# A change to a kernel

A Trainium2 kernel in raw Bass. Each change is traced through the code before it is run; then its result is given, and at the end why.

## The inputs

From the reference program:

~~~python
D_MODEL = 1024
BATCH = 1
SEQ = 512
DEPTH = 1
GRID_W = 64
CTX_LEN = 256
MIX_WIDTH = D_MODEL
FOURIER_HEAD_DIM = 64
FOURIER_WIDTH = MIX_WIDTH // 4
FOURIER_HEADS = FOURIER_WIDTH // FOURIER_HEAD_DIM
SSD_WIDTH = MIX_WIDTH - FOURIER_WIDTH
SSD_HEAD_DIM = 64
SSD_HEADS = SSD_WIDTH // SSD_HEAD_DIM
SSD_GROUPS = 4
SSD_STATE = 128
GROUP_STATE = SSD_GROUPS * SSD_STATE
CONV_WIDTH = 3
CHUNK = 128
D_FF = 2816
N_MOD = 9
MACARON_WEIGHT = 0.5
EPS = 1e-6
CONV_DIM = GROUP_STATE + SSD_WIDTH + GROUP_STATE
PROJ_WIDTH = FOURIER_WIDTH + SSD_WIDTH + CONV_DIM + 2 * SSD_HEADS
DEPTH_2 = 2
HEAD_DIM = 64
BLOCK = 128
ROPE_THETA = 10000.0
FOX_HEADS = 8
DSA_HEADS = 8
IDX_HEADS = 4
IDX_DIM = 64
DSA_TOPK_MAX = 256
RET_HEADS = 8
SWA_Q_HEADS = 8
SWA_KV_HEADS = 2
SWA_WINDOW = 128
N_BRANCH = 4
BRANCH_WIDTH = 8 * HEAD_DIM
N_IN = sum(COL_SIZES)
_drawn_inputs = setup_inputs
def setup_inputs(seed=0):
    out = dict(first_inputs(seed))
    for name, value in second_inputs(seed + 1).items():
        if name != "x":
            out[name + "_2"] = value
    return out
def setup_inputs(seed=0):
    import zlib
    import numpy as np
    out = dict(_drawn_inputs(seed))
    spreads = {}
    factors = {'conv_b': 2.938,
     'd_skip': 3.075,
     'forget_bias_2': 40.416,
     'ret_norm_2': 6.945,
     'attn_sinks_2': 97.107,
     'ffn_norm_2': 3.054,
     'conv_b_2': 5.849,
     'final_norm_2': 21.71}
    for name, (base, spread) in spreads.items():
        noise = np.random.default_rng([zlib.crc32(name.encode()), seed]).standard_normal(out[name].shape)
        drawn = base * np.exp(spread * noise) if base else spread * noise
        out[name] = jnp.asarray(drawn.astype(out[name].dtype))
    for name, factor in factors.items():
        out[name] = (out[name] * factor).astype(out[name].dtype)
    return out
~~~

## The kernel

This version passes the check below. Parts that the changes do not touch are left out, as marked.

~~~python
from contextlib import ExitStack
import numpy as np
import concourse.bass as bass
from concourse import mybir
F32 = mybir.dt.float32
F32R = mybir.dt.float32r
ALU = mybir.AluOpType
ACT = mybir.ActivationFunctionType
AX = mybir.AxisListType
D = 1024
L = 512
LC = 256
FF = 2816
NH = 12
# ... lines 15 to 18 left out
QA, KA, VA, FA, QB, KB, VB, QI, KI, WI, QC, KC, VC, GC, QD, KD, VD, GT = (
    0, 512, 1024, 1536, 1544, 2056, 2120, 2184, 2440, 2504, 2508, 3020, 3532, 4044, 4556, 5068, 5196, 5324)
def plan():
    s = []
    def fm(key, pieces):
        s.append((key, tuple(pieces), 0, 8, sum(p[3] for p in pieces)))
    def cols(key, name, i, at, n):
        for c in range(0, n, 128):
            fm(key, [(name, i, at + c, 128)])
    def tm(key, pieces):
        n = sum(p[3] for p in pieces)
        if 8 * n <= CAP:
            s.append((key, tuple(pieces), 0, 8, n))
        else:
            s.append((key, tuple(pieces), 0, 4, n))
            s.append((key, tuple(pieces), 4, 4, n))
    def ffn(n, g_name, g_at, u_name, u_at, d_name, i):
        for g in range(2):
            for j in range(11 * g, 11 * g + 11):
                fm(n, [(g_name, i, g_at + 128 * j, 128)])
                fm(n, [(u_name, i, u_at + 128 * j, 128)])
            for m in range(8):
                s.append((n, ((d_name, i, 128 * m, 128),), 11 * g, 6, 128))
                s.append((n, ((d_name, i, 128 * m, 128),), 11 * g + 6, 5, 128))
    ffn("ffn1", "ffn1_w_gate", 0, "ffn1_w_up", 0, "ffn1_w_down", 0)
    ffn("ffn1c", "ffn1_w_gate", 0, "ffn1_w_up", 0, "ffn1_w_down", 0)
    tm("dt", [("w_in", 0, DT0, 24)])
    tm("uf", [("w_in", 0, 0, 256)])
    cols("z", "w_in", 0, Z0, 768)
    tm("cdt", [("w_in", 0, DT0, 24)])
    cols("cxb", "w_in", 0, XS0, 1280)
    cols("xbc", "w_in", 0, C0, 1792)
    cols("wo", "w_out", 0, 0, 1024)
    ffn("ffn2", "ffn2_w_gate", 0, "ffn2_w_up", 0, "ffn2_w_down", 0)
# ... lines 53 to 61 stand in the diff
        tm("vbwf", [(w2, l, VB, 64), (w2, l, WI, 4), (w2, l, FA, 8)])
        cols("qa", w2, l, QA, 512)
# ... lines 64 to 82 stand in the diff
    return s
def offsets(stream):
    at, where, out = 0, {}, []
    for _, pieces, k0, nk, nc_ in stream:
# ... lines 87 to 90 left out
        out.append(where[k])
    return out, at
PAR = [("ada_b", 72), ("n1pre", 8), ("n1post", 8), ("mpre", 8), ("mpost", 8), ("n2pre", 8), ("n2post", 8),
# ... lines 94 to 149 left out
class Eng:
# ... lines 151 to 157 left out
    def do(self, fn, after=(), inc=True):
        self.wait(after)
        if not inc:
            fn(self.e)
            return None
        self.n += 1
        fn(self.e).then_inc(self.sem, 1)
        return (self.sem, self.n)
    def now(self):
        return (self.sem, self.n)
# ... lines 168 to 186 left out
class Ring:
    def __init__(self, aps):
        self.slots, self.i = [Slot(a) for a in aps], 0
    def take(self):
        for _ in self.slots:
            s = self.slots[self.i % len(self.slots)]
            self.i += 1
            if not s.out:
# ... lines 195 to 209 stand in the diff
def program(nc, WS, AW, XT, CT, FW, PR, CN, OUT):
    STREAM = plan()
    OFF, _ = offsets(STREAM)
    ctx = ExitStack()
    names = [0]
    def sbuf(stack, shape, dt=F32):
        names[0] += 1
        return stack.enter_context(nc.sbuf_tensor(f"b{names[0]}", shape, dt))
    with ctx:
        def sem(n):
            return ctx.enter_context(nc.semaphore(n))
        P = Eng(nc.tensor, sem("s_pe"))
        A = Eng(nc.scalar, sem("s_act"))
        V = Eng(nc.vector, sem("s_dve"))
        G = Eng(nc.gpsimd, sem("s_pool"))
        S = Eng(nc.sync, sem("s_sp"))
# ... lines 226 to 230 left out
        def dma(eng, out, in_, after=()):
            k = didx[0] % ND
            didx[0] += 1
            eng.wait([after, (dsem[k], dcount[k])] if dcount[k] else after)
            dcount[k] += 16
            eng.e.dma_start(out, in_).then_inc(dsem[k], 16)
            return (dsem[k], dcount[k])
# ... lines 238 to 241 left out
        HH = sbuf(ctx, [128, 8, L], F32R)
        HL = sbuf(ctx, [128, 8, L], F32R)
        par = sbuf(ctx, [128, NPAR])
        mod = sbuf(ctx, [128, 72, 2])
        gn = sbuf(ctx, [128, 9, 8])
        cc = sbuf(ctx, [128, 8, 2])
        io = sbuf(ctx, [128, 256])
        idr = sbuf(ctx, [128, 12], F32R)
        ident, ones = io[:, 0:128], io[:, 128:256]
        eps = sbuf(ctx, [128, 1])
        T = Ring([sbuf(ctx, [128, 512]) for _ in range(5)])
        TB = Ring([sbuf(ctx, [128, 512]) for _ in range(5)])
        PSt = [ctx.enter_context(nc.psum_tensor(f"ps{i}", [128, 512], F32)) for i in range(8)]
        PS = Ring(PSt[0:6])
        PY = Ring(PSt[6:8])
        def pv(name, i=0, n=1):
            return par[:, PAT[name] + i:PAT[name] + i + n]
        st = {"dma": 0, "split": 0, "use": 0}
        raw_tok, raw_free, split_tok, split_free = {}, [[] for _ in range(NR)], {}, [[] for _ in range(NS)]
        def pump_dma(limit):
            while st["dma"] < min(limit, len(STREAM)):
                c = st["dma"]
                _, _, _, nk, n = STREAM[c]
                k = c % NR
                S.wait(raw_free[k])
# ... lines 267 to 270 left out
        def pump_split(limit):
            while st["split"] < min(limit, len(STREAM)):
                c = st["split"]
                _, _, _, nk, n = STREAM[c]
# ... lines 275 to 285 left out
        def next_w(key):
            c = st["use"]
            assert STREAM[c][0] == key, (STREAM[c][0], key)
            st["use"] += 1
            _, _, k0, nk, n = STREAM[c]
            w = W()
            w.n, w.nk, w.k, w.k0 = n, nk, c % NS, k0
            pump_split(c + NS)
            w.tok = split_tok[c]
            w.hi = whi[w.k][:, 0:nk * n].rearrange("p (t n) -> p t n", t=nk)
            w.lo = wlo[w.k][:, 0:nk * n].rearrange("p (t n) -> p t n", t=nk)
            return w
        def done_w(w, tok):
            split_free[w.k] = [tok]
        def barrier():
            t = [e.now() for e in (P, A, V, G) if e.n] + [(dsem[k], dcount[k]) for k in range(ND) if dcount[k]]
# ... lines 302 to 307 stand in the diff
                a = after(k)
                for n, (u, v) in enumerate(((0, 0), (0, 1), (1, 0))):
# ... lines 310 to 315 stand in the diff
            while k < nk:
                w = next_w(key)
                t = mm3(b[:, 0:N], b.free, lambda i: (w.hi[:, i - k, :], w.lo[:, i - k, :]), src,
                        list(range(k, k + w.nk)), lambda i: [w.tok, rdy[i]], k == 0, k + w.nk == nk)
                done_w(w, t)
                k += w.nk
            return b, t
        def lin_fm(key, count, src, rdy, N, evac, nk=8):
            for m in range(count):
                b, t = fm_tile(key, nk, src, rdy, N)
                evac(m, b, t)
                yield
        def lin_tm(key, count, src, rdy, nb, evac):
            for c in range(count):
                banks, k = [PS.take() for _ in range(nb)], 0
                while k < 8:
                    w = next_w(key)
                    for tb in range(nb):
                        b = banks[tb]
                        t = mm3(b[:, 0:w.n], b.free,
                                lambda i: tuple(x[:, 128 * tb:128 * tb + 128] for x in src(i)),
                                lambda i: (w.hi[:, i - k, :], w.lo[:, i - k, :]), list(range(k, k + w.nk)),
                                lambda i: [w.tok, rdy[i]], k == 0, k + w.nk == 8)
                        if tb == nb - 1:
                            done_w(w, t)
                        if k + w.nk == 8:
                            evac(c, tb, b, t)
                    k += w.nk
                yield
# ... lines 345 to 348 left out
        class Norm:
            def __init__(self, N, n=8):
                self.b, self.N, self.n, self.i, self.held = PY.take(), N, n, 0, None
            def add(self, tile, tok):
# ... lines 353 to 397 left out
        def addnorm(dst, dtoks, tiles, toks, N, gain, nr, out):
            r, t = nr.finish()
            for i in range(8):
# ... lines 401 to 408 left out
                yield
        def src_of(hi, lo, N):
            return lambda k: (hi[:, k, 0:N], lo[:, k, 0:N])
        hsrc = src_of(HH, HL, L)
        d0 = dma(A, par[:, :], PR)
        d1 = dma(A, io[:, :], CN[:, 0:256])
        d2 = dma(A, X[:, :, :], XT.rearrange("p (t n) -> p t n", t=8))
        c_tok = [d1]
        e_tok = V.do(lambda e: e.memset(eps[:, :], 1e-6))
        i_tok = V.do(lambda e: e.tensor_copy(idr[:, :], io[:, 0:12]), [d1])
        m_tok = []
# ... lines 420 to 447 stand in the diff
            if half is None:
                f = lambda e: e.scalar_tensor_tensor(gn[:, i, :], s, 1.0, pv(gname, 0, 8), ALU.add, ALU.mult)
            else:
                f = lambda e: e.scalar_tensor_tensor(gn[:, i, :], s, half, pv(gname, 0, 8), ALU.mult, ALU.mult)
            return V.do(f, [mt[idx], d0])
        def shift(idx, which):
            return lambda i: mod[:, 8 * idx + i, which:which + 1]
        def gain(i):
            return lambda t: gn[:, i, t:t + 1]
        def parg(name, at=0):
            return lambda t: pv(name, at + t)
        def ffn(key, ph, Y, ytok, src, rdy, N, conv=None, norm=None):
            hh = sbuf(ph, [128, 11, N], F32R)
            hl = sbuf(ph, [128, 11, N], F32R)
            for g in range(2):
                hr = []
                for j in range(11):
                    jj = 11 * g + j
                    bg, tg = fm_tile(key, 8, src, rdy, N)
# ... lines 467 to 475 left out
                    else:
                        def taps(bb, tt, o, f):
                            w0, w1, w2 = (pv("cw2", conv * 132 + 44 * r + f) for r in range(3))
                            a = A.do(lambda e: e.activation(o[:, 0:N], bb[:, 0:N], ACT.Identity,
                                                            bias=pv("cb2", conv * 44 + f), scale=w2), [tt, o.free])
# ... lines 481 to 524 left out
        def conv_silu(out, b, t, ch, N, after):
            w0, w1, w2 = (pv("conv_w", 14 * r + ch) for r in range(3))
# ... lines 527 to 536 left out
        def turn(dst, src, nb, after):
            b = PS.take()
            for i in range(nb):
                p = P.do(lambda e: e.transpose(b[:, 128 * i:128 * i + 128], src[:, 128 * i:128 * i + 128], ident),
                         [after, b.free if i == 0 else None, c_tok], inc=(i == nb - 1))
            a = A.do(lambda e: e.activation(dst, b[:, 0:128 * nb].rearrange("p (i n) -> p i n", i=nb), ACT.Copy), [p])
            b.free = [a]
            return a, p
        def upto(strip, j, lo, n, ofs=0):
            at = 385 + lo - 128 * j + ofs
            return strip[:, at:at + n]
        pump_dma(NR)
# ... lines 549 to 555 stand in the diff
            barrier()
        cstk = ExitStack()
        CX = sbuf(cstk, [128, 8, LC])
        HC = sbuf(cstk, [128, 8, LC], F32R)
        LW = sbuf(cstk, [128, 8, LC], F32R)
        dcx = dma(A, CX[:, :, :], CT.rearrange("p (t n) -> p t n", t=8))
        cx = tiles_of(CX)
        rdyc = []
        ystk = ExitStack()
        yx, ytx = sbuf(ystk, [128, 8, L]), [None] * 8
        with ExitStack() as ph:
            ring = Ring([sbuf(ph, [128, 1024]) for _ in range(2)])
# ... lines 568 to 575 stand in the diff
                v = gains(*a_)
            m_tok = [v]
            barrier()
        toks, rdy = [], []
        with ExitStack() as ph:
            yc, ytc = sbuf(ph, [128, 8, LC]), [None] * 8
            hold = {}
            def side():
                yield from addnorm(x, [d2] * 8, tiles_of(yx), ytx, L, gain(1), nx, toks)
                yield from prenorm(x, toks, L, gain(2), shift(3, 0), [P.now()], rdy, HH, HL)
                hold["n"] = Norm(LC)
# ... lines 587 to 593 stand in the diff
        ystk.close()
        mx = ExitStack()
        h0 = sbuf(mx, [128, 2, 4, 192])
# ... lines 597 to 611 left out
        with ExitStack() as ph:
# ... lines 613 to 621 left out
            with ExitStack() as p2:
# ... lines 623 to 711 left out
                rdyc = []
# ... lines 713 to 715 left out
                barrier()
# ... lines 717 to 762 left out
            barrier()
# ... lines 764 to 781 left out
        state, arfree, gt_, ztoks, ybs = {}, [[None, None], [None, None]], {}, [None] * 6, {}
# ... lines 783 to 814 left out
        def u1(h, i):
            hp, hf, hb = h % 2, h, 12 + h
            lo, hi = 128 * i, 128 * i + 128
# ... lines 818 to 827 left out
            if i < 3:
                al = A.do(lambda e: e.activation(q[:, hi:512], ar[:, hp, 0, hi:512], ACT.Exp,
                                                 bias=nacol[:, i, hf:hf + 1]), [art, act_, q.free])
# ... lines 831 to 833 left out
        def u2(h, i):
            hf, hb = h, 12 + h
            lo, hi = 128 * i, 128 * i + 128
# ... lines 837 to 866 left out
        units = [(h, i) for h in range(NH) for i in range(4)]
# ... lines 868 to 881 left out
        rdy = [None] * 8
# ... lines 883 to 914 left out
        barrier()
        mx.close()
        cstk.close()
        with ExitStack() as ph:
# ... lines 919 to 929 left out
            barrier()
        with ExitStack() as ph:
# ... lines 932 to 938 left out
            barrier()
        for l in range(2):
            with ExitStack() as ph:
# ... lines 942 to 944 left out
                MG = sbuf(ph, [128, 8, L])
                yf = sbuf(ph, [128, 4, L])
                yh = sbuf(ph, [128, 4, L], F32R)
                yl = sbuf(ph, [128, 4, L], F32R)
                Q1, Q2 = sbuf(ph, [128, 4, L]), sbuf(ph, [128, 4, L])
                K1, V1 = sbuf(ph, [128, 4, L]), sbuf(ph, [128, 4, L])
                KB_, VB_ = sbuf(ph, [128, 2, L]), sbuf(ph, [128, 4, 76])
# ... lines 952 to 961 left out
                def rope(dst, toks_, free=None):
                    def ev(m, b, t):
                        q, r = T.take(), T.take()
                        a = A.do(lambda e: e.activation(q[:, :], b[:, :], ACT.Copy), [t, q.free])
                        for k in range(4):
                            o, i = 32 * k, 32 * (k ^ 1)
                            a = A.do(lambda e: e.activation(r[o:o + 32, :], b[i:i + 32, :], ACT.Copy), [r.free])
                        b.free = [a]
                        v = V.do(lambda e: e.tensor_tensor(q[:, :], q[:, :], cos, ALU.mult), [a, dc])
                        v2 = V.do(lambda e: e.tensor_tensor(r[:, :], r[:, :], sin, ALU.mult), [a])
                        v3 = V.do(lambda e: e.tensor_tensor(dst[:, m, :], r[:, :], q[:, :], ALU.add), [v, v2, free])
                        q.free = r.free = [v3]
                        toks_[m] = v3
                    return ev
                def keep(dst, toks_):
                    def ev(m, b, t):
                        toks_[m] = A.do(lambda e: e.activation(dst[:, m, :], b[:, :], ACT.Copy), [t])
                        b.free = [toks_[m]]
                    return ev
                def keep_tm(dst, toks_, w, free=None):
                    def ev(c, tb, b, t):
                        a = A.do(lambda e: e.activation(dst[:, tb, 256 * c:256 * c + w], b[:, 0:w], ACT.Copy),
                                 [t, free])
                        b.free = [a]
                        toks_.append(a)
                    return ev
                def heads(qT, kT, vt, q_tok, k_tok, v_tok, kof, vof, mask, spans, yt, yfree, extra=None, sink=None):
                    units = [(t, j, p_) for t in range(4) for j in range(4) for p_ in range(2)]
                    state, banks = {}, {}
                    def s1(u):
                        t, j, p_ = units[u]
                        h = 2 * t + p_
                        lo, hi = spans(j)
                        n = hi - lo
                        rows = slice(64 * p_, 64 * p_ + 64)
                        b = PS.take()
                        p = P.do(lambda e: e.matmul(b[:, 0:n], qT[rows, t, 128 * j:128 * j + 128],
                                                    kT[rows, kof(h), lo:hi], start=True, stop=(extra is None)),
                                 [q_tok[t], k_tok[kof(h)], b.free], inc=extra is None)
                        if extra is not None:
                            for k, row in enumerate((nFh, nFl)):
# ... lines 1003 to 1009 stand in the diff
                                                                  ALU.add, ALU.max, s[:, 0:1]), [p, mt_, Lg.free])
                        b.free = [v]
                        if sink is None:
                            v = V.do(lambda e: e.tensor_scalar(s[:, 1:2], s[:, 0:1], -1.0, None, ALU.mult), [v])
# ... lines 1014 to 1040 stand in the diff
                    def s3(u):
                        t, j, p_ = units[u]
                        h = 2 * t + p_
                        Pt, a, n, lo = state.pop(u)
                        if j == 0 and p_ == 0:
                            banks[t] = PY.take()
                        yb = banks[t]
                        nb = n // 128
                        for i in range(nb):
                            p = P.do(lambda e: e.matmul(
                                yb[64 * p_:64 * p_ + 64, 128 * j:128 * j + 128],
                                vt[:, lo // 128 + i, vof(h):vof(h) + 64], Pt[:, 128 * i:128 * i + 128],
                                start=(i == 0), stop=(i == nb - 1)),
                                [a, v_tok, yb.free if j == 0 else None], inc=(i == nb - 1))
                        Pt.free = [p]
# ... lines 1056 to 1072 stand in the diff
                        p = P.do(lambda e: e.matmul(b[:, 0:n], Q2[rows, h // 2, 128 * j:128 * j + 128],
                                                    KB_[rows, 0, 0:n], start=True, stop=True), [qit, kt[0], b.free])
                        q = TB.take()
                        a = A.do(lambda e: e.activation(q[:, 0:n], b[:, 0:n], ACT.Relu), [p, q.free])
                        b.free = [a]
                        if h == 0:
                            v = V.do(lambda e: e.tensor_scalar(sc[:, 0:n], q[:, 0:n], wi[:, j, 0:1], None, ALU.mult),
                                     [a, wit, sc.free])
                        else:
                            v = V.do(lambda e: e.scalar_tensor_tensor(sc[:, 0:n], q[:, 0:n], wi[:, j, h:h + 1],
# ... lines 1083 to 1092 stand in the diff
                    for r in range(16):
                        mx8 = top[:, 8 * (r % 2):8 * (r % 2) + 8]
                        v = V.do(lambda e: e.max(mx8, cur[:, 0:n]), [v])
                        v = V.do(lambda e: e.match_replace(cur[:, 0:n], mx8, cur[:, 0:n], -3e38), [v])
                        yield
                    m8t[j] = V.do(lambda e: e.tensor_scalar(m8[j][:, 0:n], cur[:, 0:n], -2e38, 8.0 * NEG,
                                                            ALU.is_gt, ALU.mult), [v])
                    yield
                def retention(yt, yfree, D0, D1):
                    units = [(h, i) for h in range(8) for i in range(4)]
                    state, banks, dhs = {}, {}, {}
                    ring = Ring([D0, D1])
                    def c1(u):
# ... lines 1106 to 1117 left out
                        s, tk = dhs[h]
# ... lines 1119 to 1124 left out
                    def c2(u):
                        h, i = units[u]
                        q, v, n = state.pop(u)
                        if i == 0 and h % 2 == 0:
                            banks[h // 2] = PY.take()
                        yb = banks[h // 2]
                        p = P.do(lambda e: e.matmul(yb[64 * (h % 2):64 * (h % 2) + 64, 128 * i:512],
                                                    V1[:, i, 64 * h:64 * h + 64], q[:, 0:n],
                                                    start=(i == 0), stop=(i == 3)), [v, vtt, yb.free])
                        q.free = [p]
# ... lines 1135 to 1141 stand in the diff
                        p = P.do(lambda e: e.matmul(b[:, :], blk[:, :], r[:, :], start=True, stop=True),
                                 [a, dc, b.free])
                        v = V.do(lambda e: e.tensor_tensor(d[:, :], r[:, :], b[:, :], ALU.subtract), [p, d.free])
                        b.free = [v]
                        a = A.do(lambda e: e.activation(r[:, :], d[:, :], ACT.Square), [v])
                        yield
                        b = PS.take()
                        p = P.do(lambda e: e.matmul(b[:, :], blk[:, :], r[:, :], start=True, stop=True), [a, b.free])
                        a = A.do(lambda e: e.activation(r[:, :], b[:, :], ACT.Sqrt, bias=eps[:, :]), [p])
                        b.free = [a]
                        v = V.do(lambda e: e.reciprocal(r[:, :], r[:, :]), [a])
                        yt[t] = V.do(lambda e: e.scalar_tensor_tensor(yf[:, t, :], d[:, :], pv("rn", 4 * l + t),
# ... lines 1154 to 1188 stand in the diff
                                         [v, mgt[mm]])
                                q.free = [v]
                            mgt[mm] = v
                            yield
                def take_y(yt):
                    out = [split(yh[:, t, :], yl[:, t, :], yf[:, t, :], [yt[t], y_free[0]]) for t in range(4)]
                    return out, [o for t in out for o in t]
                mgt, m8t, sel_p, y_free = [None] * 8, [None] * 4, [None], [None]
                flat_mg = MG[:, :, :].rearrange("p a b -> p (a b)")
# ... lines 1198 to 1202 left out
                qit, kt, vtt = [None] * 2, [None] * 2, []
# ... lines 1204 to 1206 left out
                def forget():
                    for i in range(4):
                        v = V.do(lambda e: e.scalar_tensor_tensor(
                            lf[:, i, :], VB_[:, i, 68:76], -1.0, pv("fb", 8 * l, 8), ALU.mult, ALU.subtract),
                            [vtt])
                    v = softplus(lf[:, :, :], [tmp[:, i, :, :] for i in range(4)], [v])
                    yield
                    b = PS.take()
                    for j in range(4):
                        p = P.do(lambda e: e.matmul(b[0:8, :], lf[:, j, :], upto(strip, j, 0, 512),
                                                    start=(j == 0), stop=(j == 3)),
                                 [v, dst_, b.free if j == 0 else None])
                    v = V.do(lambda e: e.tensor_scalar(nF, b[0:8, :], 8.0, None, ALU.mult), [p])
                    b.free = [v]
                    nft.append(split(nFh, nFl, nF, [v]))
# ... lines 1222 to 1268 stand in the diff
                def ev_w(m, b, t):
                    nt[m] = V.do(lambda e: e.tensor_tensor(X[:, m, :], X[:, m, :], b[:, :], ALU.add), [t, toks[m]])
                    b.free = [nt[m]]
                run(lin_fm("wo2", 8, hsrc, rdy, L, ev_w))
                toks, rdy = nt, []
                run(prenorm(x, toks, L, parg("fn", 8 * l), None, [P.now()], rdy, HH, HL))
                barrier()
            with ExitStack() as ph:
                Y, yt = sbuf(ph, [128, 8, L]), [None] * 8
                run(ffn("ffnb", ph, Y, yt, hsrc, rdy, L, conv=l))
# ... lines 1279 to 1283 left out
                barrier()
# ... lines 1285 to 1289 left out
        for i in range(8):
# ... lines 1291 to 1293 left out
            tk = dma(S, OUT[:, 512 * i:512 * i + 512], q[:, :], [v])
            q.free = [tk]
            ot.append(tk)
        S.wait(ot)
        assert st["use"] == len(STREAM)
def kernel(**inputs):
# ... lines 1300 to 1304 left out
    def cols(v, n):
        return v.reshape(n, 128).T
# ... lines 1307 to 1313 left out
    for (_, pieces, k0, nk, n), at in zip(stream, off):
# ... lines 1315 to 1323 left out
    par = {
        "ada_b": cols(g["ada_b"], 72), "n1pre": cols(g["ffn1_norm_pre"], 8), "n1post": cols(g["ffn1_norm_post"], 8),
        "mpre": cols(g["mix_norm_pre"], 8), "mpost": cols(g["mix_norm_post"], 8),
        "n2pre": cols(g["ffn2_norm_pre"], 8), "n2post": cols(g["ffn2_norm_post"], 8),
        "conv_w": cols(g["conv_w"], 42), "conv_b": cols(g["conv_b"], 14),
        "dskip": rep(g["d_skip"]), "ssdn": cols(g["ssd_norm"], 6),
        "c": cols(g["c"], 8), "cctx": cols(g["c_ctx"], 8),
        "dtb": rep(g["dt_bias"]), "alog": rep(g["a_log"]),
        "an": cols(g["attn_norm_2"], 16), "rn": cols(g["ret_norm_2"], 8), "fn": cols(g["ffn_norm_2"], 16),
        "cw2": cols(g["conv_w_2"], 264), "cb2": cols(g["conv_b_2"], 88), "fin": cols(g["final_norm_2"], 8),
        "sink": rep(g["attn_sinks_2"]), "fb": rep(g["forget_bias_2"]),
    }
    pr = _np.concatenate([par[k] for k, _ in PAR], axis=1)
# ... lines 1337 to 1343 stand in the diff
    args = [nc.dram_tensor(k, a.shape, _mybir.dt.float32, kind="ExternalInput").ap() for k, a in arrays.items()]
    out = nc.dram_tensor("out_0", (128, 4096), _mybir.dt.float32, kind="ExternalOutput").ap()
    program(nc, *args, out)
    r = _run(nc, [arrays], core_ids=[0])
    y = r.results[0]["out_0"].reshape(128, 8, 512)
    return y.transpose(2, 1, 0).reshape(1, 512, 1024)
~~~

## The check

Each version is built for the chip and then run in the instruction-level simulator with its race detector on. The run must end, and the outputs must be finite and agree with the reference within bounds. A version can fail by a data race, a semaphore race, a deadlock, NaN or inf, wrong values, a read of memory that it has not written, or a refusal by the build. The simulator fills memory that was never written with NaN and refuses most reads of bytes that still belong to an earlier tile.

## Change 1, to the kernel above

~~~diff
--- before.py
+++ after.py
@@ -53,9 +53,18 @@
     for l in range(2):
         w2 = "w_in_2"
         def branch(n):
+            if n == 0:
+                cols("gt", w2, l, GT, 1024)
+                after_first()
             for m in range(0, 8, 2):
+                if n > 0:
+                    cols("gt", w2, l, GT + 1024 * n + 128 * m, 256)
                 s.append(("br", (("w_branch_2", (l, n), 128 * m, 256),), 0, 4, 256))
-                cols("gt", w2, l, GT + 1024 * n + 128 * m, 256)
+        def after_first():
+            cols("qd", w2, l, QD, 512)
+            cols("kc", w2, l, KC, 512)
+            tm("vc", [(w2, l, VC, 256)])
+            tm("vc", [(w2, l, VC + 256, 256)])
         cols("qi", w2, l, QI, 256)
         fm("kbi", [(w2, l, KI, 64), (w2, l, KI, 64)])
         fm("kbi", [(w2, l, KB, 64), (w2, l, KB, 64)])
@@ -64,19 +73,15 @@
         cols("ka", w2, l, KA, 512)
         tm("va", [(w2, l, VA, 256)])
         tm("va", [(w2, l, VA + 256, 256)])
-        cols("qb", w2, l, QB, 512)
         fm("kd", [(w2, l, KD, 64), (w2, l, KD, 64)])
         fm("kd", [(w2, l, KD + 64, 64), (w2, l, KD + 64, 64)])
         tm("vd", [(w2, l, VD, 128)])
-        cols("qd", w2, l, QD, 512)
+        cols("qb", w2, l, QB, 512)
         branch(0)
-        cols("kc", w2, l, KC, 512)
-        tm("vc", [(w2, l, VC, 256)])
-        tm("vc", [(w2, l, VC + 256, 256)])
         cols("qc", w2, l, QC, 512)
         branch(1)
+        cols("gc", w2, l, GC, 512)
         branch(3)
-        cols("gc", w2, l, GC, 512)
         branch(2)
         cols("wo2", "w_out_2", l, 0, 1024)
         ffn("ffnb", "w_up_2", 0, "w_up_2", FF, "w_down_2", l)
@@ -195,15 +200,6 @@
                 s.out = True
                 return s
         raise AssertionError("all slots of a ring are held")
-def run(fore, back=(), pace=1.0):
-    back, due = iter(back), 0.0
-    for _ in fore:
-        due += pace
-        while due >= 1.0:
-            due -= 1.0
-            next(back, None)
-    for _ in back:
-        pass
 def chain(*gens):
     for g in gens:
         yield from g
@@ -302,6 +298,25 @@
             for e in (P, A, V, G):
                 e.wait(t)
             return t
+        bg = {"gen": None, "rate": 0.0, "due": 0.0}
+        def tick(us):
+            gen = bg["gen"]
+            if gen is None:
+                return
+            bg["due"] += us * bg["rate"]
+            while bg["due"] >= 1.0:
+                bg["due"] -= 1.0
+                bg["gen"] = None
+                next(gen, None)
+                bg["gen"] = gen
+        def run(fore, back=(), rate=0.0):
+            back = iter(back)
+            bg.update(gen=back, rate=rate, due=0.0)
+            for _ in fore:
+                pass
+            bg["gen"] = None
+            for _ in back:
+                pass
         def mm3(ps, ps_free, lhs, rhs, ks, after, first=True, last=True):
             t = None
             for k in ks:
@@ -310,6 +325,9 @@
                     begin, end = first and k == ks[0] and n == 0, k == ks[-1] and n == 2
                     t = P.do(lambda e: e.matmul(ps, lhs(k)[u], rhs(k)[v], start=begin, stop=last and end),
                              [a, ps_free if begin else None], inc=end)
+                if k != ks[-1]:
+                    tick(3 * ps.shape[-1] / 2400.0)
+            tick(3 * ps.shape[-1] / 2400.0)
             return t
         def fm_tile(key, nk, src, rdy, N):
             b, k = PS.take(), 0
@@ -420,28 +438,41 @@
         cat = [A.do(lambda e: e.activation(cc[:, :, 0], pv("c", 0, 8), ACT.Silu), [d0]),
                A.do(lambda e: e.activation(cc[:, :, 1], pv("cctx", 0, 8), ACT.Silu), [d0])]
         mt = [None] * 9
-        def ada(ring, order):
-            pend = []
-            def load(m):
-                s = ring.take()
-                pend.append((m, s, dma(S, s[:, :], AW[m], s.free)))
-            def use():
-                m, s, tk = pend.pop(0)
-                b = PS.take()
-                for k in range(8):
-                    p = P.do(lambda e: e.matmul(b[:, 0:2], s[:, 128 * k:128 * k + 128], cc[:, k, :],
-                                                start=(k == 0), stop=(k == 7)), [tk, cat, b.free], inc=k == 7)
+        def ada(ring, blocks):
+            pend, todo = [], [(n, kp) for n in blocks for kp in range(4)]
+            def load():
+                if todo:
+                    n, kp = todo.pop(0)
+                    s = ring.take()
+                    pend.append((n, kp, s, dma(S, s[:, :], AW[4 * n + kp], s.free)))
+            for _ in range(len(ring.slots)):
+                load()
+            while pend:
+                n, kp, s, tk = pend.pop(0)
+                if kp == 0:
+                    b = PS.take()
+                for k in range(2):
+                    p = P.do(lambda e: e.matmul(b[0:2, :], cc[:, 2 * kp + k, :], s[:, 512 * k:512 * k + 512],
+                                                start=(kp == 0 and k == 0), stop=(kp == 3 and k == 1)),
+                             [tk, cat, b.free], inc=k == 1)
                 s.free = [p]
-                v = V.do(lambda e: e.tensor_scalar(mod[:, m, :], b[:, 0:2], pv("ada_b", m), None, ALU.add), [p, d0])
-                b.free = [v]
-                mt[m // 8] = v
-            for m in order:
-                if len(pend) == len(ring.slots):
-                    use()
+                load()
+                if kp == 3:
+                    q = T.take()
+                    a = A.do(lambda e: e.activation(q[0:2, :], b[0:2, :], ACT.Copy), [p, q.free])
+                    b.free = [a]
                     yield
-                load(m)
-            while pend:
-                use()
+                    b = PS.take()
+                    for i in range(4):
+                        p = P.do(lambda e: e.transpose(b[:, 2 * i:2 * i + 2], q[0:2, 128 * i:128 * i + 128],
+                                                       ident[0:2, 0:2]), [a, b.free, c_tok], inc=i == 3)
+                    q.free = [p]
+                    bv = b[:, 0:8].rearrange("p (i w) -> p i w", w=2)
+                    for w in range(2):
+                        v = V.do(lambda e: e.tensor_tensor(mod[:, 4 * n:4 * n + 4, w], bv[:, :, w],
+                                                           pv("ada_b", 4 * n, 4), ALU.add), [p, d0])
+                    b.free = [v]
+                    mt[n // 2] = v
                 yield
         def gains(i, idx, which, gname, half):
             s = mod[:, 8 * idx:8 * idx + 8, which]
@@ -549,7 +580,7 @@
         x = tiles_of(X)
         with ExitStack() as ph:
             ring = Ring([sbuf(ph, [128, 1024]) for _ in range(12)])
-            run(ada(ring, range(16)))
+            run(ada(ring, range(4)))
             m_tok = [gains(0, 1, 0, "n1pre", None), gains(6, 1, 1, "n1pre", None)]
             rdy = []
             run(prenorm(x, [d2] * 8, L, gain(0), shift(0, 0), [], rdy, HH, HL))
@@ -568,8 +599,8 @@
             nx = Norm(L)
             def side():
                 yield from prenorm(cx, [dcx] * 8, LC, gain(6), shift(0, 1), [], rdyc, HC, LW)
-                yield from ada(ring, range(16, 72))
-            run(ffn("ffn1", ph, yx, ytx, hsrc, rdy, L, norm=nx), side(), 2.2)
+                yield from ada(ring, range(4, 18))
+            run(ffn("ffn1", ph, yx, ytx, hsrc, rdy, L, norm=nx), side(), 0.3)
             for a_ in ((1, 2, 0, "n1post", 0.5), (2, 4, 0, "mpre", None), (3, 5, 0, "mpost", 1.0),
                        (4, 7, 0, "n2pre", None), (5, 8, 0, "n2post", 0.5), (7, 2, 1, "n1post", 0.5),
                        (8, 4, 1, "mpre", None)):
@@ -587,7 +618,7 @@
             class Late:
                 def add(self, tile, tok):
                     hold["n"].add(tile, tok)
-            run(ffn("ffn1c", ph, yc, ytc, src_of(HC, LW, LC), rdyc, LC, norm=Late()), side(), 1.0)
+            run(ffn("ffn1c", ph, yc, ytc, src_of(HC, LW, LC), rdyc, LC, norm=Late()), side(), 0.3)
             toks_c = []
             run(addnorm(cx, [dcx] * 8, tiles_of(yc), ytc, LC, gain(7), hold["n"], toks_c))
             barrier()
@@ -1003,7 +1034,7 @@
                                 p = P.do(lambda e: e.matmul(b[:, 0:n], idr[0:8, h:h + 1].to_broadcast([8, 128]),
                                                             row[:, lo:hi], start=False, stop=(k == 1)), [extra],
                                          inc=k == 1)
-                        Lg, Pm = TB.take(), TB.take()
+                        Lg = TB.take()
                         mk, mt_ = mask(j)
                         s = stat[:, u, :]
                         v = V.do(lambda e: e.tensor_tensor_reduce(Lg[:, 0:n], b[:, 0:n], mk, 0.125, -3e38,
@@ -1014,27 +1045,26 @@
                         else:
                             v = V.do(lambda e: e.tensor_scalar(s[:, 1:2], s[:, 0:1], sink(h), -1.0, ALU.max, ALU.mult),
                                      [v])
-                        a = A.do(lambda e: e.activation(Pm[:, 0:n], Lg[:, 0:n], ACT.Exp, bias=s[:, 1:2],
-                                                        accum_out=s[:, 2:3]), [v, Pm.free])
+                        a = A.do(lambda e: e.activation(Lg[:, 0:n], Lg[:, 0:n], ACT.Exp, bias=s[:, 1:2],
+                                                        accum_out=s[:, 2:3]), [v])
                         if sink is not None:
                             a = A.do(lambda e: e.activation(s[:, 3:4], sink(h), ACT.Exp, bias=s[:, 1:2]), [v])
-                        state[u] = (Lg, Pm, a, n, lo)
+                        state[u] = (Lg, a, n, lo)
                     def s2(u):
-                        Lg, Pm, a, n, lo = state[u]
+                        Lg, a, n, lo = state[u]
                         s = stat[:, u, :]
                         v = None
                         if sink is not None:
                             v = V.do(lambda e: e.tensor_tensor(s[:, 2:3], s[:, 2:3], s[:, 3:4], ALU.add), [a])
                         v = V.do(lambda e: e.reciprocal(s[:, 4:5], s[:, 2:3]), [a, v])
-                        v = V.do(lambda e: e.tensor_scalar(Lg[:, 0:n], Pm[:, 0:n], s[:, 4:5], None, ALU.mult), [v])
-                        Pm.free = [v]
+                        v = V.do(lambda e: e.tensor_scalar(Lg[:, 0:n], Lg[:, 0:n], s[:, 4:5], None, ALU.mult), [v])
                         b = PS.take()
                         for i in range(n // 128):
                             p = P.do(lambda e: e.transpose(b[:, 128 * i:128 * i + 128],
                                                            Lg[:, 128 * i:128 * i + 128], ident),
                                      [v, b.free], inc=(i == n // 128 - 1))
                         Lg.free = [p]
-                        Pt = TB.take()
+                        Pt = T.take()
                         a = A.do(lambda e: e.activation(Pt[:, 0:n], b[:, 0:n], ACT.Copy), [p, Pt.free])
                         b.free = [a]
                         state[u] = (Pt, a, n, lo)
@@ -1056,17 +1086,19 @@
                         if j == 3 and p_ == 1:
                             yt[t] = A.do(lambda e: e.activation(yf[:, t, :], yb[:, :], ACT.Copy), [p, yfree])
                             yb.free = [yt[t]]
-                    for k in range(len(units) + 2):
-                        if 0 <= k - 2:
-                            s3(k - 2)
-                        if 0 <= k - 1 < len(units):
-                            s2(k - 1)
+                    for k in range(len(units) + 4):
+                        if 0 <= k - 4:
+                            s3(k - 4)
+                            yield
+                        if 0 <= k - 2 < len(units):
+                            s2(k - 2)
+                            yield
                         if k < len(units):
                             s1(k)
-                        yield
+                            yield
                 def select(j):
                     n = 128 * (j + 1)
-                    sc, wk = T.take(), T.take()
+                    sc = T.take()
                     for h in range(4):
                         rows = slice(64 * (h % 2), 64 * (h % 2) + 64)
                         b = PS.take()
@@ -1083,10 +1115,11 @@
                                                                       sc[:, 0:n], ALU.mult, ALU.add), [a, v])
                         q.free = [v]
                         sel_p[0] = [p]
+                        yield
                     v = V.do(lambda e: e.tensor_tensor(sc[:, 128 * j:n], sc[:, 128 * j:n], cm[:, 384:512], ALU.add),
                              [v, dc])
                     v = V.do(lambda e: e.tensor_copy(m8[j][:, 0:n], sc[:, 0:n]), [v])
-                    sc.free = wk.free = [v]
+                    sc.free = [v]
                     yield
                     top = stat[:, 0:16, :].rearrange("p a b -> p (a b)")
                     cur = m8[j]
@@ -1135,7 +1168,7 @@
                         state["p"] = p
                     def norm(t):
                         yb, p = banks[t], state["p"]
-                        r, d = TB.take(), TB.take()
+                        r, d = T.take(), T.take()
                         a = A.do(lambda e: e.activation(r[:, :], yb[:, :], ACT.Copy), [p, r.free])
                         yb.free = [a]
                         b = PS.take()
@@ -1154,35 +1187,49 @@
                                                                       r[:, :], ALU.mult, ALU.mult), [v, yfree])
                         r.free = d.free = [yt[t]]
                         yield
-                    for k in range(len(units) + 1):
-                        if k >= 1:
-                            c2(k - 1)
+                    for k in range(len(units) + 3):
+                        if k >= 3:
+                            c2(k - 3)
+                            yield
                         if k < len(units):
                             c1(k)
+                            yield
+                        if k >= 3 and (k - 3) % 8 == 7:
+                            yield from norm((k - 3) // 8)
+                def gate(mm):
+                    b2, t2 = fm_tile("gt", 8, hsrc, rdy, L)
+                    return b2, t2
+                def gates_first():
+                    for mm in range(8):
+                        b2, t2 = gate(mm)
+                        mgt[mm] = A.do(lambda e: e.activation(MG[:, mm, :], b2[:, :], ACT.Sigmoid), [t2, nft])
+                        b2.free = [mgt[mm]]
                         yield
-                        if k >= 1 and (k - 1) % 8 == 7:
-                            yield from norm((k - 1) // 8)
                 def branch(first, yr):
                     for m in range(0, 8, 2):
-                        w, bs = next_w("br"), []
+                        qs = []
+                        if not first:
+                            for j in range(2):
+                                b2, t2 = gate(m + j)
+                                q = T.take()
+                                a = A.do(lambda e: e.activation(q[:, :], b2[:, :], ACT.Sigmoid), [t2, q.free])
+                                b2.free = [a]
+                                qs.append((q, a))
+                        w = next_w("br")
                         for j in range(2):
-                            b = PS.take()
+                            mm, b = m + j, PS.take()
                             t = mm3(b[:, :], b.free,
                                     lambda k: (w.hi[:, k, 128 * j:128 * j + 128], w.lo[:, k, 128 * j:128 * j + 128]),
                                     lambda k: (yh[:, k, :], yl[:, k, :]), list(range(4)), lambda k: [w.tok, yr[k]])
-                            bs.append((b, t))
-                        done_w(w, t)
-                        y_free[0] = [t]
-                        for j in range(2):
-                            (b, t), mm = bs[j], m + j
-                            b2, t2 = fm_tile("gt", 8, hsrc, rdy, L)
-                            q = T.take()
-                            a = A.do(lambda e: e.activation(q[:, :], b2[:, :], ACT.Sigmoid), [t2, q.free])
-                            b2.free = [a]
+                            if j == 1:
+                                done_w(w, t)
+                                y_free[0] = [t]
                             if first:
-                                v = V.do(lambda e: e.tensor_tensor(MG[:, mm, :], b[:, :], q[:, :], ALU.mult), [a, t])
-                                b.free = q.free = [v]
+                                v = V.do(lambda e: e.tensor_tensor(MG[:, mm, :], b[:, :], MG[:, mm, :], ALU.mult),
+                                         [mgt[mm], t])
+                                b.free = [v]
                             else:
+                                q, a = qs[j]
                                 v = V.do(lambda e: e.tensor_tensor(q[:, :], b[:, :], q[:, :], ALU.mult), [a, t])
                                 b.free = [v]
                                 v = V.do(lambda e: e.tensor_tensor(MG[:, mm, :], MG[:, mm, :], q[:, :], ALU.add),
@@ -1222,47 +1269,48 @@
                     yield
                 nft = []
                 qa, ka, va = [None] * 4, [None] * 4, []
-                run(chain(lin_fm("qa", 4, hsrc, rdy, L, keep(Q1, qa)), lin_fm("ka", 4, hsrc, rdy, L, keep(K1, ka)),
-                          lin_tm("va", 2, hsrc, rdy, 4, keep_tm(V1, va, 256))),
-                    chain(forget(), select(1), select(2), select(3)), 4.0)
-                barrier()
                 ya, yb_, yc_, yd = [None] * 4, [None] * 4, [None] * 4, [None] * 4
                 qb, kd, vd_, qd = [None] * 4, [None] * 2, [], [None] * 4
-                run(chain(lin_fm("qb", 4, hsrc, rdy, L, rope(Q2, qb, sel_p[0])),
+                run(chain(lin_fm("qa", 4, hsrc, rdy, L, keep(Q1, qa)), lin_fm("ka", 4, hsrc, rdy, L, keep(K1, ka)),
+                          lin_tm("va", 2, hsrc, rdy, 4, keep_tm(V1, va, 256)),
                           lin_fm("kd", 2, hsrc, rdy, L, rope(KD_, kd)),
                           lin_tm("vd", 1, hsrc, rdy, 4, keep_tm(VD_, vd_, 128))),
+                    chain(forget(), select(1), select(2), select(3)), 1.0)
+                run(chain(lin_fm("qb", 4, hsrc, rdy, L, rope(Q2, qb, sel_p[0])), gates_first()),
                     heads(Q1, K1, V1, qa, ka, va, lambda h: h // 2, lambda h: 64 * h,
                           lambda j: (cm[:, 384 - 128 * j:512], dc), lambda j: (0, 128 * (j + 1)), ya, None,
-                          extra=nft), 3.0)
+                          extra=nft), 1.6)
                 fr1 = P.now()
                 y_free[0] = [fr1]
                 yr, yfree = take_y(ya)
-                run(chain(lin_fm("qd", 4, hsrc, rdy, L, rope(Q1, qd, fr1)), branch(True, yr)),
+                qt, kt2, vtt2 = [None] * 4, [None] * 4, []
+                run(chain(lin_fm("qd", 4, hsrc, rdy, L, rope(Q1, qd, fr1)),
+                          lin_fm("kc", 4, hsrc, rdy, L, rope(K1, kt2, fr1)),
+                          lin_tm("vc", 2, hsrc, rdy, 4, keep_tm(V1, vtt2, 256, fr1)), branch(True, yr)),
                     heads(Q2, KB_, VB_, qb, kt, vtt, lambda h: 1, lambda h: 0,
                           lambda j: (cm[:, 384:512], dc) if j == 0 else (m8[j][:, 0:128 * (j + 1)], m8t[j]),
-                          lambda j: (0, 128 * (j + 1)), yb_, yfree), 3.0)
+                          lambda j: (0, 128 * (j + 1)), yb_, yfree), 1.2)
                 fr2 = P.now()
                 yr, yfree = take_y(yb_)
-                qt, kt, vtt = [None] * 4, [None] * 4, []
-                run(chain(lin_fm("kc", 4, hsrc, rdy, L, rope(K1, kt, fr1)),
-                          lin_tm("vc", 2, hsrc, rdy, 4, keep_tm(V1, vtt, 256, fr1)),
-                          lin_fm("qc", 4, hsrc, rdy, L, rope(Q2, qt, fr2)), branch(False, yr)),
+                run(chain(lin_fm("qc", 4, hsrc, rdy, L, rope(Q2, qt, fr2)), branch(False, yr)),
                     heads(Q1, KD_, VD_, qd, kd, vd_, lambda h: h // 4, lambda h: 64 * (h // 4),
                           lambda j: (cm[:, 384:512], dc) if j == 0 else (band, dc),
                           lambda j: (0, 128) if j == 0 else (128 * j - 128, 128 * j + 128), yd, yfree,
-                          sink=lambda h: pv("sink", 8 * l + h)), 2.0)
+                          sink=lambda h: pv("sink", 8 * l + h)), 1.2)
+                fr3 = P.now()
                 yr, yfree = take_y(yd)
-                bfree = [P.now(), V.now(), A.now()]
-                run(branch(False, yr), retention(yc_, yfree, KB_[:, 0, :], KB_[:, 1, :]), 5.0)
+                kt, vtt = kt2, vtt2
+                bfree = [fr2, V.now(), A.now()]
                 gtok = [None] * 4
                 def ev_g(m, b, t):
-                    q = T.take()
-                    a = A.do(lambda e: e.activation(q[:, :], b[:, :], ACT.Silu), [t, q.free])
-                    b.free = [a]
-                    v = V.do(lambda e: e.tensor_tensor(yf[:, m, :], yf[:, m, :], q[:, :], ALU.mult), [a, yc_[m]])
-                    q.free = [v]
+                    gtok[m] = A.do(lambda e: e.activation(Q1[:, m, :], b[:, :], ACT.Silu), [t, fr3])
+                    b.free = [gtok[m]]
+                run(chain(lin_fm("gc", 4, hsrc, rdy, L, ev_g), branch(False, yr)),
+                    retention(yc_, yfree, KB_[:, 0, :], KB_[:, 1, :]), 1.1)
+                for m in range(4):
+                    v = V.do(lambda e: e.tensor_tensor(yf[:, m, :], yf[:, m, :], Q1[:, m, :], ALU.mult),
+                             [yc_[m], gtok[m]])
                     gtok[m] = split(yh[:, m, :], yl[:, m, :], yf[:, m, :], [v, y_free[0]])
-                run(lin_fm("gc", 4, hsrc, rdy, L, ev_g))
                 run(branch(False, gtok))
                 rdy = [split(HH[:, i, :], HL[:, i, :], MG[:, i, :], [mgt[i], P.now()]) for i in range(8)]
                 nt = [None] * 8
@@ -1337,7 +1385,7 @@
     def fm(x):
         x = x.reshape(x.shape[1], 8, 128)
         return _np.ascontiguousarray(x.transpose(2, 1, 0)).reshape(128, -1)
-    aw = _np.ascontiguousarray(g["ada_w"][0].reshape(8, 128, 72, 128).transpose(2, 1, 0, 3)).reshape(72, 128, 1024)
+    aw = _np.ascontiguousarray(g["ada_w"][0].reshape(4, 2, 128, 18, 512).transpose(3, 0, 2, 1, 4)).reshape(72, 128, 1024)
     arrays = {"in_w": ws, "in_ada": aw, "in_x": fm(g["x"]), "in_ctx": fm(g["ctx"]), "in_fw": _np.ascontiguousarray(g["fourier_w"][0]),
               "in_par": _np.ascontiguousarray(pr), "in_const": constants()}
     nc = _bacc.Bacc("TRN2", target_bir_lowering=False, num_devices=1)
~~~

### Trace

1. Hunks in order.
 - `plan()`: weight chunks reordered.
 - Module `run` removed. A nested `run(fore, back, rate)` with `tick` is added; `mm3` calls `tick` after each k.
 - `ada`: 512-wide blocks, `AW[4*n+kp]`, output in `b[0:2,:]`, four transposes, `mod` written.
 - Ranges `range(4)` and `range(4, 18)`, rates 0.3.
 - `heads`: exp in place in `Lg`, `Pt` from `T`, skew 2/4.
 - `select`: no `wk`, one more yield per head.
 - `retention`: `norm` temporaries from `T`, skew 3.
 - `gates_first` fills `MG` early. `branch` computes gates before products.
 - The mixer's runs are rearranged, one `barrier()` goes, and `Q1` holds the SiLU gate.
 - `aw` is re-laid.

2. Does the weight order match? The plan per layer after `ka`, `va` is kd×2, vd, qb×4, gt×8, qd×4, kc×4, vc, br×4, qc×4, [gt, gt, br]×4, gc×4, [gt, gt, br]×4, [gt, gt, br]×4. Run 1 consumes qa, ka, va, kd, vd; run 2 qb and eight gates; run 3 qd, kc, vc, `branch(True)`; run 4 qc, `branch(False)`; run 5 gc, `branch(False)`; then the last branch. Branch numbers 0, 1, 3, 2 pair with `ya`, `yb_`, `yd`, `gtok`. In `branch`, m=0 takes gt 0 and 1 and then br 0:256; m=6 takes gt 6 and 7. `after_first` is bound before `branch(0)` is called. The asserts in `next_w` hold.

3. `ada`. For block n, row 256kp+128k+p of the weight must sit at partition p, column 512k. `reshape(4, 2, 128, 18, 512).transpose(3, 0, 2, 1, 4)` gives (n, kp, p, k, c), flattened to row 4n+kp. The stationary operand `cc[:, 2*kp+k, :]` is [128,2] and the moving one is [128,512], so the output is two partitions of one full bank, 2 KiB. Start is at kp=0,k=0 and stop at kp=3,k=1. Transpose i puts [2,128] into `b[:, 2i:2i+2]`; `bv[:, :, w]` is [128,4] and matches `pv("ada_b", 4*n, 4)`. One PSUM input per Vector instruction is legal. Blocks 0..3 set `mt[0]`, `mt[1]`, which shift 0 and gain 1 use; 4..17 set `mt[2]`..`mt[8]`. A slot is refilled only after `s.free = [p]`, through `dma(S, ..., s.free)`. With two slots, two loads are pending and each use frees one. This closes.

4. Can `tick` re-enter a generator or corrupt an accumulation? `bg["gen"] = None` precedes `next(gen, None)`, so an `mm3` inside a background step does not recurse. The foreground bank stays marked out until `b.free` is assigned, so background steps use other banks, and `start=True` clears bits only in its own bank (the Trainium skill's PSUM page: the zero region is the 2 KiB bank by written quadrants).

5. Do the six `PS` banks suffice? `lin_tm` with nb=4 holds four while ticking. In run 1 the background is `forget` and `select`; each takes one bank and frees it before its next yield. Peak is 5. In run 3 vc holds four while `s1` or `s2` holds one. `ada` keeps one across yields against an FFN foreground that holds one at a time. No exhaustion there.

6. Does `T` (5 slots) suffice? In `heads`, iteration k runs `s3(k-4)`, `s2(k-2)`, `s1(k)`. At k=2 `s2(0)` takes `Pt`; at k=3 `s2(1)`; at k=4 `s3(0)` frees and `s2(2)` takes. Two `Pt` at most. A non-first branch holds two `q` during the br product: four in all. Rope takes two with no tick inside: four. For `retention`, `norm` holds `r`, `d`, plus two from the branch, again four. The `q` from `c1` is outstanding three deep; its ring is in lines left out. `TB` in `heads` holds two `Lg`: `s2(k-2)` frees before `s1(k)` takes. No overflow appears in printed code.

7. Does background code use a token that is still `None`? Run 2 `heads` needs `qa`, `ka`, `va` and `nft`, all finished in run 1, since `run` drains `back`. Run 3 needs `qb` (run 2), `kt`, `vtt`, `m8t`. The lists passed are the old ones, because the rebinding `kt, vtt = kt2, vtt2` follows run 4. Run 4 needs `qd` (run 3), `kd`, `vd_` (run 1). `retention` reads the rebound names after it, with `qt` filled in run 4. All exist.

8. `hold["n"]` in `ffn1c`: is it set before the first `add`? The rate is 0.3 step per µs and each k at N=256 adds 0.32 µs. Group 0: 22×8 + 8×11 = 264 ks; group 1 gates: 176 ks. That is 440×0.32 = 141 µs, or about 42 steps, if `add` comes in the second down projection. The side has 8 yields from `addnorm` and two passes of eight or so in `prenorm`, near 25. The bodies of `prenorm` and `add` are left out; the margin looks sufficient.

9. Write-after-read on reused tiles. `Q1`: rope for qd waits `fr1`, taken after run 2 drained, so PE reads are covered; the SiLU write waits `fr3`, taken after run 4. `K1`, `V1` wait `fr1`. `Q2` for qb waits `sel_p[0]`, the last select matmul; for qc it waits `fr2`. `KB_` as `D0`, `D1` is covered by `bfree` holding `fr2`. `P.now()` could miss an unincremented matmul if evaluated mid-tile; the one such place, `side` in `ffn1c`, protects `HH`/`HL`, while the open tile reads `HC`/`LW`. Harmless.

10. The removed barrier: `select` writes `stat` through `top`, then `heads` writes `stat[:, u, :]`. Both are Vector; the last `tensor_scalar` of `select` waits on the preceding `match_replace`, so later Vector writes follow its completion. The Scalar writes to `s[:,2:3]` wait on `v`. Between two `heads` calls, the reciprocal in `s2` waits `a`, ordering Scalar reads of the bias before the next Vector write.

11. `MG` early: `flat_mg` carries scratch whose definition is left out. `gates_first` waits `nft`, the split that follows `lf` → matmul → `nF`, so scratch up to `nF` is retired. Would `nFh`, `nFl`, read by `heads` meanwhile, lie in `MG`? `y_free[0] = [fr1]` delays writes of `yh`, `yl` until those reads end, which fits F32R rows kept there; the defining lines are not printed. Nothing printed shows an overlap. The same holds for `KD_` and `VD_`, now written in run 1.

12. In-place exp: source and destination are the same elements, and the Vector scale waits through the reciprocal on `a`. `Lg.free = [p]` comes after the transposes. The `yf` path: `norm` waits `yfree`; the final product waits `yc_[m]`, `gtok[m]`; the split waits `y_free[0]`, the last branch matmul. In `branch(True)`, `MG` is multiplied in place after `mgt[mm]`. These close.

13. Weighing: no certain fault is found. The riskiest new access is the `MG` write by `gates_first` during forget-attention; it is closed by `[t2, nft]` as far as the print shows. Residual risk lies in unprinted aliases, the ring used by `c1`, and older `run` calls whose third argument now counts per microsecond. The forecast is a pass.

Verdict before the run: it passes the check (chance of passing: 77 in 100).

### Result

The version passed the check.

## Why change 1 passed

A near version failed with a data race:

~~~text
RaceCondition: Single-core race (core 0)
READ(b17) without proper synchronization with prior op WRITE(b17) that updates s_d1 to 16, but this READ only waited on s_d1 >= 0. The prior op is SDMA packets on HWDGE queue of Activation (qActDynamicHW) engines 0,1,2,3,4,5,6,7,8,9,10,11,12,13,14,15 (#1 on engine 0).
Prior Instruction I-50 : ACT DMACopy out=[dt.float32@b17_set:[[256, 128], [1, 256]]] in=[dt.float32@in_const_set:[[12680, 128], [1, 256]]] queue=qActDynamicHW mode=Copy oob_is_err=True cce_op=AluOpType.bypass single_packet=False ant_dge_precooked=True  update:S[s_d1]+=16
[cut]
~~~

From that version to this one:

~~~diff
--- before.py
+++ after.py
@@ -466,5 +466,5 @@
                     for i in range(4):
                         p = P.do(lambda e: e.transpose(b[:, 2 * i:2 * i + 2], q[0:2, 128 * i:128 * i + 128],
-                                                       ident[0:2, 0:2]), [a, b.free], inc=i == 3)
+                                                       ident[0:2, 0:2]), [a, b.free, c_tok], inc=i == 3)
                     q.free = [p]
                     bv = b[:, 0:8].rearrange("p (i w) -> p i w", w=2)
@@ -1277,5 +1277,4 @@
                           lin_tm("vd", 1, hsrc, rdy, 4, keep_tm(VD_, vd_, 128))),
                     chain(forget(), select(1), select(2), select(3)), 1.0)
-                sfree = [V.now()]
                 run(chain(lin_fm("qb", 4, hsrc, rdy, L, rope(Q2, qb, sel_p[0])), gates_first()),
                     heads(Q1, K1, V1, qa, ka, va, lambda h: h // 2, lambda h: 64 * h,
~~~

The easiest place to break is the rewritten `ada`. The old one used no identity: its matmuls wrote `[128,2]` columns directly. The new one turns `q[0:2, ...]` with `P.do(lambda e: e.transpose(...))` against `ident[0:2, 0:2]`, so the Tensor engine reads `io` during the first `run(ada(ring, range(4)))`, right after start. `io` is filled by `d1 = dma(A, io[:, :], CN[:, 0:256])`. The other waits do not cover it: `tk` is a weight load, `cat` follows `d0`, `a` is a Scalar copy of PSUM. `i_tok` waits on `d1`, but on Vector. What keeps it right is `c_tok` in `[a, b.free, c_tok]`, with `c_tok = [d1]`.

The near version had `[a, b.free]`. Its message names I-50, an Activation-queue copy of 256 columns from `in_const` into b17, which matches `d1` and `io`, and a read that waited only on `s_d1 >= 0`. The reading instruction is cut; it follows that it is this transpose, since adding `c_tok` to its waits ended the failure and the only other difference is the unused `sfree = [V.now()]`, which issues no instruction. The rule comes from the message and from the Trainium skill's DMA page: data has landed only when the full 16 has arrived. In the kernel before the change, `turn` protected its own use of `ident` with the same `c_tok`.

The trace in hindsight. The outcome was right, but the deciding wait was missed: step 3 checks the layout, flags and slots of `ada` and mentions its transposes, yet never asks who fills `ident` or names `c_tok`, and still ends "This closes". Step 13 ranked the `MG` write as riskiest instead. The recounts hold: 440 × 0.32 is about 141 µs, about 42 steps at rate 0.3. Steps 6 (the ring of `c1`), 8 (yields of `prenorm`) and 11 (where `nFh`, `nFl`, `KD_` and `VD_` lie) rested on left-out lines or a guess. The pass settles that no ring ran out and that `hold["n"]` was set in time, both while the program is built, and in the simulator that no such alias raced; on such a race it says nothing about the chip.

To carry over. When a rewritten helper gains a new constant operand such as an identity and runs near kernel start, find the DMA that fills it and check that the reading engine's waits cover that DMA's full count.
